# A change to a kernel

A Trainium2 kernel in raw Bass. Each change is traced through the code before it is run; then its result is given, and at the end why.

## The inputs

From the reference program:

~~~python
D_MODEL = 1024
BATCH = 1
SEQ = 512
DEPTH = 2
D_MLSTM = D_MODEL
N_MLSTM_HEADS = 4
MLSTM_HEAD_DIM = D_MLSTM // N_MLSTM_HEADS
D_CONV = D_MODEL
N_CONV_GROUPS = 8
D_MIX = D_MLSTM + D_CONV
D_IN_PROJ = 2 * D_MLSTM + 2 * D_CONV
MLSTM_CONV_K = 4
CONFORMER_CONV_K = 31
CHUNK = 128
D_FF = 4 * D_MODEL
N_ADA = 6
EPS = 1e-6
DEPTH_2 = 1
HEAD_DIM = 64
A_HEADS = 8
A_KV_HEADS = 2
IDX_HEADS = 8
IDX_DIM = 64
TOPK_MAX = 256
B_HEADS = 8
B_KV_HEADS = 2
WINDOW = 128
Q_BLOCK = 128
D_FF_2 = 4 * D_MODEL
ROPE_THETA = 10000.0
RMS_EPS = 1e-6
LN_EPS = 1e-6
A_Q = A_HEADS * HEAD_DIM
A_KV = A_KV_HEADS * HEAD_DIM
IDX_Q = IDX_HEADS * IDX_DIM
B_Q = B_HEADS * HEAD_DIM
B_KV = B_KV_HEADS * HEAD_DIM
SPLIT_SIZES = (A_Q, A_KV, A_KV, IDX_Q, IDX_DIM, IDX_HEADS, B_Q, B_KV, B_KV, D_MODEL, D_MODEL)
D_IN = sum(SPLIT_SIZES)
_drawn_inputs = setup_inputs
def setup_inputs(seed=0):
    out = dict(first_inputs(seed))
    for name, value in second_inputs(seed + 1).items():
        if name != "x":
            out[name + "_2"] = value
    return out
def setup_inputs(seed=0):
    import zlib
    import numpy as np
    out = dict(_drawn_inputs(seed))
    spreads = {}
    factors = {'b_conv_m': 4.332,
     'g_mh': 3.299,
     'b_dw': 3.629,
     'b_cn': 6.398,
     'attn_norm_w_2': 5.682,
     'idx_k_norm_w_2': 8.0,
     'idx_k_norm_b_2': 8.0,
     'sinks_2': 33.28,
     'mlp_norm_w_2': 3.331,
     'final_norm_w_2': 8.011}
    for name, (base, spread) in spreads.items():
        noise = np.random.default_rng([zlib.crc32(name.encode()), seed]).standard_normal(out[name].shape)
        drawn = base * np.exp(spread * noise) if base else spread * noise
        out[name] = __import__('jax').numpy.asarray(drawn.astype(out[name].dtype))
    for name, factor in factors.items():
        out[name] = (out[name] * factor).astype(out[name].dtype)
    return out
~~~

## The kernel

This version passes the check below. Parts that the changes do not touch are left out, as marked.

~~~python
from contextlib import ExitStack
import numpy as np
import concourse.bass as bass
from concourse import mybir
ALU = mybir.AluOpType
ACT = mybir.ActivationFunctionType
F32 = mybir.dt.float32
F32R = mybir.dt.float32r
P = 128
T = 512
D = 1024
NT = D // P
LAYERS = 2
HEADS = 4
BLK = T // P
FF = 4
# ... lines 17 to 36 left out
O_GLU, O_XM, O_V, O_Q, O_K, O_VT, O_Z, O_HEAD, O_OUTH, O_FF = 0, 16, 24, 32, 40, 48, 56, 64, 80, 88
FF_TILES = 16
LAYER_TILES = O_FF + FF * FF_TILES
# ... lines 40 to 47 left out
class Signal:
    def __init__(self, sem, layer=0, group=0):
        self.sem, self.layer, self.group = sem, layer, group
# ... lines 51 to 62 left out
        self.eng, self.sem, self.n, self.loops, self.began = eng, sem, 0, [], []
# ... lines 64 to 67 left out
    def wait(self, n=None):
        v = self.n if n is None else n
        for register, per in self.loops:
            v = register * per + v
        self.eng.wait_ge(self.sem, v)
# ... lines 73 to 133 left out
def layer_plan():
# ... lines 135 to 151 left out
    for g in range(FF):
        plan.hidden_group(O_FF + g * FF_TILES)
    assert len(plan.used) == LAYER_CHUNKS + 1
    return plan
LAYER = layer_plan()
# ... lines 157 to 159 left out
SELECTED = float(np.float32(-3e38))
# ... lines 161 to 171 left out
PAIR_OF = {o + m: p for p, o in enumerate(FIRST_OF) for m in range(2 if p != 2 else 1)}
# ... lines 173 to 187 left out
def second_plan():
    plan = Plan(width={CHUNK_OF[2]: NT * IK})
    plan.quad(FIRST_OF[0])
    for p, o in enumerate(FIRST_OF):
# ... lines 192 to 206 left out
def program(nc, w, out):
    ctx = ExitStack()
    with ctx:
        def sb(name, shape, dt=F32):
            return ctx.enter_context(nc.sbuf_tensor(name, shape, dt))
        def ps(name):
            return ctx.enter_context(nc.psum_tensor(name, [P, T], F32))
        def sem(name):
            return ctx.enter_context(nc.semaphore(name))
# ... lines 216 to 223 left out
        sb("head_room", [P, HEAD_ROOM])
        slots_f, slots_r = [], []
        for k, (start, end) in enumerate(zip(starts, starts[1:])):
            with nc.sbuf_tensor(f"slot{k}_f", [P, end - start], F32) as slot_f:
                slots_f.append(slot_f)
            slots_r.append(sb(f"slot{k}_r", [P, end - start], F32R))
        region_f, region_r = Region(slots_f, starts), Region(slots_r, starts)
        def tile(slot, t, n=T):
            return region_f[:, slot + t * T:slot + t * T + n]
        def tile_r(slot, t):
            return region_r[:, slot + t * T:slot + (t + 1) * T]
        with nc.sbuf_tensor("ring_f", [P, RING, KC, CW], F32) as ring_f:
            pass
        ring_low = sb("ring_low", [P, RING, KC, CW], F32R)
        ring_high = sb("ring_high", [P, RING, KC, CW], F32R)
        X = sb("X", [P, NT, T])
        ident = sb("ident", [P, P])
        ones = sb("ones", [P, P])
# ... lines 242 to 247 stand in the diff
        floor_rows = sb("floor_rows", [P, P])
        sqt = sb("sqt", [P, 2, T])
        va = sb("va", [P, 2, T])
        mod = [sb(f"mod{l}", [P, 48]) for l in range(LAYERS)]
        ada_acc = sb("ada_acc", [P, T])
        scale = sb("scale", [P, 4 * NT])
        shift = sb("shift", [P, 2 * NT])
        cact = sb("cact", [P, NT])
        small = sb("small", [P, 64])
        ident_sums = sb("ident_sums", [P, 2 * HEADS])
        one_gain = sb("one_gain", [P, 2, 2, 2])
        zero = small[:, 0:1]
        bgate = small[0:8, 1:2]
        bgate_all = small[:, 1:2]
        eps_col = small[:, 2:3]
        one_col = small[:, 3:4]
        idle = small[:, 4:5]
# ... lines 265 to 269 left out
        PB = [ps(f"product{i}") for i in range(4)]
        PM = [ps(f"side{i}") for i in range(4)]
# ... lines 272 to 286 left out
        first_rows = [ada_acc[:], sqt[:, 0, :]]
# ... lines 288 to 294 left out
        one_row = ones[0:HEADS, 0:1].to_broadcast([HEADS, T])
# ... lines 296 to 298 left out
        tap = [sqt[:, 0, :], sqt[:, 1, :], va[:, 0, :], va[:, 1, :]]
# ... lines 300 to 314 left out
        LG = [sqt[:, 0, :], sqt[:, 1, :], va[:, 0, :], va[:, 1, :]]
# ... lines 316 to 337 left out
        done = Signal(sem("product_done"), LAYER.used[-1], 2 * FF_CHUNKS)
        head_done = Signal(sem("head_product_done"), 3 * HEADS)
        taken = [Signal(sem(f"product_taken{b}"), LAYER_TILES // 4, FF_TILES // 4) for b in range(4)]
        consts = Signal(sem("constants_ready"))
        x_loaded = Signal(sem("x_loaded"))
        c_loaded = Signal(sem("c_loaded"))
        first_loaded = [Signal(sem(f"first_ada_loaded{k}")) for k in range(ADA_GLU)]
        c_cols = Signal(sem("c_columns"))
        c_act = Signal(sem("c_activated"))
        xt_done = Signal(sem("x_transposed"))
        params_loaded = Signal(sem("params_loaded"), 16 * PARAM_DMAS)
        cols_done = Signal(sem("param_columns_done"), 1)
        ada_loaded = [Signal(sem(f"ada_loaded{b}"), 0, 16 * ADA_GROUP) for b in range(2)]
        ada_used = Signal(sem("ada_used"), 0, ADA_GROUP)
        ada_summed = Signal(sem("ada_summed"), 0, ADA_GROUP)
        ada_cols = Signal(sem("ada_columns"), 0, ADA_GROUP)
        y_sq = Signal(sem("output_squares"), 2 * NT)
# ... lines 355 to 360 stand in the diff
        y_rstd = Signal(sem("output_rstd"), 2)
        y_spread = Signal(sem("output_rstd_spread"), 2)
        x_summed = Signal(sem("residual_squares_summed"), 2)
        x_root = Signal(sem("residual_root"), 2)
        x_rstd = Signal(sem("residual_rstd"), 2)
        x_spread = Signal(sem("residual_rstd_spread"), 2)
        pair_sums = Signal(sem("head_square_sums"), HEADS)
        r_ready = Signal(sem("rstd_ready"))
        x_ready = Signal(sem("x_ready"), 16)
        hv_ready = Signal(sem("h_value_ready"), 16)
        hh_ready = Signal(sem("h_high_ready"), 16)
        hs_ready = Signal(sem("h_split_ready"), 16)
        xmh_ready = Signal(sem("xm_high_ready"), 8)
        c4_ready = Signal(sem("short_conv_ready"), 8)
        xc_ready = Signal(sem("xc_ready"), 8)
        xch_ready = Signal(sem("xc_high_ready"), 8)
        xcs_ready = Signal(sem("xc_split_ready"), 8)
# ... lines 378 to 429 left out
        cols_2 = Signal(sem("second_columns_done"))
# ... lines 431 to 474 left out
        def params_bank(layer):
            return PM[3] if layer else PB[0]
# ... lines 477 to 482 left out
        def spread_bank(t):
            return (PB[2], PB[3], PM[2], PM[3])[t % 4]
# ... lines 485 to 488 left out
        def out_square(b, t):
            return tile(SF if b else SH, t)
        def gained_square(b, t):
            return tile(SB_ if b else SC, t)
        def cross(b, k):
            return tile(SA if b else SD, k)
        def wait(eng, place, signal, n):
            eng.wait_ge(signal.sem, place.value(signal, n))
# ... lines 497 to 509 left out
        def bank(o):
            return PB[o % 4]
        block = ctx.enter_context(nc.Block())
        @block.sync
        def _(sp):
# ... lines 515 to 517 left out
            def load(plan, i, src, dst=None):
# ... lines 519 to 521 left out
                sp.dma_start(slot if dst is None else dst(slot), src).then_inc(loaded[chunk_slot(i)].sem, 16)
# ... lines 523 to 540 left out
            def load_group(plan, i0, first, second, g, after=lambda c: None):
                load_quad(plan, i0, lambda r, c: first(r, c), 0, (g * D, g * D + CW))
                after(3)
                for p in range(2, 4):
                    load_pair(plan, i0 + 2 * p, lambda r, c: first(r, c), 0, g * D + p * CW)
# ... lines 546 to 562 left out
            def load_params(l):
# ... lines 564 to 566 left out
                def param(dst, src):
                    sp.dma_start(dst, src).then_inc(params_loaded.sem, 16)
# ... lines 569 to 576 left out
            for l in range(LAYERS):
# ... lines 578 to 608 left out
                for c, (r0, r1) in enumerate(((0, 2048), (2048, 3072))):
# ... lines 610 to 651 left out
            for r, name in enumerate(("attn_norm_w_2", "mlp_norm_w_2")):
# ... lines 653 to 658 left out
            for p, (col, n) in enumerate(PROJ):
# ... lines 660 to 670 left out
            for c, (b, p) in enumerate(BRANCHES):
# ... lines 672 to 687 left out
        def _(pool):
            pool.memset(ones[:], 1.0).then_inc(pool_sem, 1)
            pool.memset(ident[:], 0.0).then_inc(pool_sem, 1)
# ... lines 691 to 699 left out
            pool.affine_select(out=ident[:], in_=ident[:], compare_op=ALU.not_equal, fill=1.0, base=0,
# ... lines 701 to 718 left out
            def sum_outputs(place, b, t):
# ... lines 720 to 723 left out
                pool.tensor_tensor(out_square(b, 0), out_square(b, 0), out_square(b, t), ALU.add).then_inc(y_sums.sem, 1)
# ... lines 725 to 727 left out
                pool.tensor_tensor(gained_square(b, 0), gained_square(b, 0), gained_square(b, t),
# ... lines 729 to 816 left out
        def _(act):
            steps = Steps(act, act_sem)
            def high_part(place, plan, i):
# ... lines 820 to 824 left out
                act.activation(whole(ring_high[:, s, :, :], n), whole(ring_f[:, s, :, :], n),
                               ACT.Copy).then_inc(high_ready.sem, 1)
            class Ahead:
                def __init__(self, plan, made, first=0):
                    self.plan, self.made, self.first = plan, made, first
                def upto(self, place, n):
                    while self.made < self.first + n:
                        high_part(place, self.plan, self.made)
                        self.made += 1
                def of(self, place, i, last=None):
                    upto = i + AHEAD + 1
                    if last is not None:
                        upto = min(upto, last)
                    self.upto(place, upto - self.first)
            def square_root_next():
                steps.did(act.activation(idle, zero, ACT.Sqrt))
                steps.wait()
            def deviation(place, sums, n, signal, at=0):
                act.activation(root[:, at:at + sums.shape[1]], sums, ACT.Sqrt, bias=eps_col,
                               scale=1.0 / n).then_inc(signal.sem, 1)
            def output_stats(place, b, slot, gain, ready, weights):
                for t in range(NT):
                    if t < CHAINED - 1:
                        weights(t)
                    ready(t)
                    act.activation(out_square(b, t), tile(slot, t), ACT.Square).then_inc(y_sq.sem, 1)
                    if t < CHAINED:
# ... lines 852 to 857 stand in the diff
                weights(NT - 1)
                wait(act, place, x_summed, b + 1)
                deviation(place, x_sums, D, x_root, BLK)
            def split_high(place, n, ahead, move=None, value=lambda t: va[:, t % 2, :], begin=None):
                for t in range(NT):
                    if begin is not None and t == BLK:
                        begin()
                    if t == (0 if begin is None else BLK):
                        ahead.upto(place, AHEAD + 1)
                    wait(act, place, hv_ready, 8 * n + t + 1)
                    if move is not None:
                        ins = act.activation(tile_r(SA, t), value(t), ACT.Identity, bias=move(t))
                    else:
                        ins = act.activation(tile_r(SA, t), value(t), ACT.Copy)
                    ins.then_inc(hh_ready.sem, 1)
                ahead.upto(place, EARLY)
            def mlp_group(place, plan, ahead, i0, o0, stats=None, last=None):
                for t in range(NT):
                    ahead.of(place, i0 + t, last)
                    wait_done(act, place, plan, o0 + t)
                    if t >= 2:
                        wait_taken(act, place, o0 + t - 2)
                    act.activation(sqt[:, t % 2, :], bank(o0 + t)[:], ACT.Relu).then_inc(relu_ready.sem, 1)
                    if t:
                        hidden_high(place, o0, t - 1)
                hidden_high(place, o0, NT - 1)
                if stats is None:
                    ahead.of(place, i0 + FF_CHUNKS - 1 + EARLY - AHEAD, last)
                else:
                    def weights(t):
                        ahead.of(place, i0 + NT + t, last)
                    stats(lambda t: wait_taken(act, place, o0 + NT + t), weights)
            def hidden_high(place, o0, t):
                wait_taken(act, place, o0 + t)
                act.activation(tile_r(SC, t), va[:, t % 2, :], ACT.Copy).then_inc(fh_ready.sem, 1)
            def conv_high(place, t):
                wait(act, place, ca_ready, t + 1)
                act.activation(tile_r(SD, t), tile(SC, t), ACT.Copy).then_inc(cah_ready.sem, 1)
            class Taps:
                def __init__(self):
                    self.made = 0
                def first(self, place):
# ... lines 900 to 916 left out
            for s in range(BLK):
                ins = act.activation(region_f[:, SF + s * D:SF + (s + 1) * D], x_rows[:, s, :], ACT.Square,
                                     accum_out=x_sums[:, s:s + 1])
# ... lines 920 to 922 left out
            def first_rows_out(k):
# ... lines 924 to 926 left out
                act.activation(first_rows[k % 2], PM[0 if k % 2 == 0 else 3][:], ACT.Copy).then_inc(ada_summed.sem, 1)
            for l in range(LAYERS):
# ... lines 929 to 943 left out
                for p in range(4):
                    for t in (2 * p, 2 * p + 1):
                        ahead.of(place, I_GLU + 4 * p + t % 2)
                        if t == 4:
                            taps.first(place)
# ... lines 949 to 965 left out
                for t in range(NT):
# ... lines 967 to 971 left out
                    steps.did(act.activation(xm(t, CONV_M - 1, T), bank(o)[:], ACT.Copy))
                    steps.wait()
                    act.activation(tile_r(SG, t), bank(o)[:], ACT.Copy).then_inc(xmh_ready.sem, 1)
# ... lines 975 to 978 left out
                for hd in range(HEADS):
                    taps.make(place, 1)
                    for t in (2 * hd, 2 * hd + 1):
# ... lines 982 to 987 left out
                        act.activation(xm(t, CONV_M - 1, T), bank(o)[:], ACT.Copy).then_inc(taken[o % 4].sem, 1)
                    for t in (2 * hd, 2 * hd + 1):
                        wait(act, place, xc_ready, t + 1)
                        act.activation(tile_r(SG, t), tile(SF, t), ACT.Copy).then_inc(xch_ready.sem, 1)
                for t in range(NT):
# ... lines 993 to 995 left out
                    act.activation(tile(SH, t), bank(o)[:], ACT.Copy).then_inc(taken[o % 4].sem, 1)
                    if t % 2:
                        taps.make(place, 1)
                for hd in range(HEADS):
                    ahead.of(place, I_K + hd // 2)
                    wait_done(act, place, LAYER, O_K + 2 * hd + 1)
                    for t in (2 * hd, 2 * hd + 1):
                        o = O_K + t
                        act.activation(tile(SG, t), bank(o)[:], ACT.Copy).then_inc(taken[o % 4].sem, 1)
                    taps.make(place, 2)
                for j in range(8):
# ... lines 1007 to 1010 left out
                    for half, signal in ((0, vhalf_ready), (1, taken[o % 4])):
                        hd = 2 * (j % 2) + half
                        at = j // 2 * HEADS + hd
                        act.activation(vtok[:, j // 2, hd * 2 * P:(hd + 1) * 2 * P], bank(o)[:, half * 2 * P:(half + 1) * 2 * P],
                                       ACT.Copy, accum_out=v_sums[:, at:at + 1]).then_inc(signal.sem, 1)
# ... lines 1016 to 1028 left out
                for t in range(NT):
# ... lines 1030 to 1032 left out
                    if t == 2:
                        wait(act, place, acol_done, 1)
                        act.activation(a_cols, PM[1][:, 0:BLK * HEADS], ACT.Copy).then_inc(acol_ready.sem, 1)
# ... lines 1036 to 1054 left out
                def conv_share(t):
                    o = o_outa(t)
                    wait_done(act, place, LAYER, o)
                    act.activation(tile(SA, t), bank(o)[:], ACT.Copy).then_inc(taken[o % 4].sem, 1)
# ... lines 1059 to 1102 left out
                def head_out_high(t):
                    wait(act, place, hy_ready, t + 1)
                    act.activation(tile_r(SF, t), va[:, t % 2, :], ACT.Copy).then_inc(hyh_ready.sem, 1)
# ... lines 1106 to 1114 left out
                with act.Fori(0, FF - 1) as g:
                    steps.enter(g, 0)
                    mlp_group(Place(l, g), LAYER, Ahead(LAYER, I_FF + EARLY), I_FF, O_FF)
                    steps.leave(FF - 1)
                mlp_group(Place(l, FF - 1), LAYER, Ahead(LAYER, I_FF + EARLY), I_FF, O_FF,
# ... lines 1120 to 1123 left out
            def swap(src, dst, signal, quadrants=4):
                for q in range(quadrants):
                    p0, p1 = q * 32, (q ^ 1) * 32
                    act.activation(dst[p0:p0 + 32, :], src[p1:p1 + 32, :], ACT.Copy).then_inc(signal.sem, 1)
            def rope(r):
# ... lines 1129 to 1134 left out
                swap(bank(o), sqt[:, r % 2, :], swapped)
# ... lines 1136 to 1138 left out
            act.activation(ik_raw, bank(U_IK)[0:IK, :], ACT.Copy).then_inc(taken[U_IK % 4].sem, 1)
# ... lines 1140 to 1152 left out
            def token_values(k, o):
                ahead.of(place, CHUNK_OF[PAIR_OF[o]])
                wait_done(act, place, SECOND, o)
                act.activation(relu_s[k], bank(o)[:], ACT.Copy).then_inc(taken[o % 4].sem, 1)
            def values_out(k):
                act.wait_ge(vt_done.sem, k + 1)
                act.activation(VT[k], PM[3][:], ACT.Copy).then_inc(vt_ready.sem, 1)
# ... lines 1160 to 1187 left out
            def scores_out(u):
# ... lines 1189 to 1192 left out
                act.activation(PT[u % 4][:, 0:n], PM[2 + u % 2][:, 0:n], ACT.Copy).then_inc(pt_ready[0].sem, 1)
            def exponents(u):
# ... lines 1195 to 1199 left out
                act.activation(LG[u % 4][:, 0:n], LG[u % 4][:, 0:n], ACT.Exp, bias=neg_max(u), scale=-1.0,
                               accum_out=exp_sum(u)).then_inc(exp_ready.sem, 1)
# ... lines 1202 to 1206 left out
            def output_out(wd):
# ... lines 1208 to 1210 left out
                if wd < 4:
                    act.activation(ot_part(region_r, B_HIGH, wd), src, ACT.Copy).then_inc(ot_high.sem, 1)
                else:
                    act.activation(ot_part(region_f, OUT_A, wd), src, ACT.Copy).then_inc(taken[o % 4].sem, 1)
            def gate_out(t):
                o = u_gate(t)
                wait_done(act, place, SECOND, o)
                act.activation(tile(SF, t), bank(o)[:], ACT.Copy).then_inc(taken[o % 4].sem, 1)
# ... lines 1219 to 1243 left out
            for t in range(4):
                act.activation(tile_r(SA, t), region_f[:, OUT_A + t * T:OUT_A + (t + 1) * T],
                               ACT.Copy).then_inc(ot_rounded.sem, 1)
# ... lines 1247 to 1249 left out
            for t in range(NT):
# ... lines 1251 to 1256 left out
                act.activation(tile_r(SH, t), va[:, t % 2, :], ACT.Copy).then_inc(mix_high.sem, 1)
            def rows_out(t):
                wait(act, place, xt_done, NT + t + 1)
                act.activation(XT[:, :, t * P:(t + 1) * P], PM[t % 4][:].rearrange("p (s c) -> p s c", s=BLK),
                               ACT.Copy).then_inc(x_ready.sem, 1)
            square_root_next()
            for t in range(NT):
# ... lines 1264 to 1266 left out
                act.activation(tile_r(SA, t), X[:, t, :], ACT.Identity, scale=gain).then_inc(hh_ready.sem, 1)
# ... lines 1268 to 1274 left out
            def square_sums(k, s, part, signal):
                at = s % 2 * D // 2 if part.shape[1] < D else 0
                return act.activation(squares_2[:, at:at + part.shape[1]], part, ACT.Square,
                                      accum_out=square_cols(k)[:, s:s + 1]).then_inc(signal.sem, 1)
            with act.Fori(0, FF - 1) as g:
                steps.enter(g, 0)
                mlp_group(Place(LAYERS, g), SECOND, Ahead(SECOND, J_FF + EARLY), J_FF, U_FF)
# ... lines 1282 to 1297 left out
            mlp_group(Place(LAYERS, FF - 1), SECOND, Ahead(SECOND, J_FF + EARLY), J_FF, U_FF, last_rows, J_FF + FF_CHUNKS)
        @block.vector
        def _(dve):
            steps = Steps(dve, dve_sem)
            pending = []
            def ada_take():
                while pending:
                    place, k, dst = pending.pop()
                    wait(dve, place, ada_cols, k + 1)
                    settled(dve)
                    if k < ADA_UNITS:
                        steps.did(dve.tensor_copy(dst, PM[1][:, 0:4]))
                    else:
                        steps.did(dve.tensor_reduce(dst, PM[1][:].rearrange("p (c k) -> p c k", c=4),
                                                    mybir.AxisListType.X, ALU.add))
            def ada_unit(place, k, dst, slot=SG):
# ... lines 1314 to 1338 left out
                pending.append((place, k, dst))
# ... lines 1340 to 1353 left out
            def normalise(place, gain, move, last_gains):
                wait(dve, place, r_ready, 1)
                def value(t):
                    if t >= 2:
                        wait(dve, place, hs_ready, t - 1)
                    dve.scalar_tensor_tensor(va[:, t % 2, :], X[:, t, :], gain(t), rb,
# ... lines 1360 to 1372 left out
            def residual_product(place, b, slot, gain, t):
                k = t if t >= CHAINED else min(t, 1)
                ins = dve.scalar_tensor_tensor(cross(b, k), PM[2][:], gain(t), tile(slot, t), ALU.mult, ALU.mult)
                if t >= CHAINED:
                    ins.then_inc(cross_ready.sem, 1)
                    return
                steps.did(ins)
                if t == 0:
                    return
                steps.wait()
                ins = dve.tensor_tensor(cross(b, 0), cross(b, 0), cross(b, 1), ALU.add)
                if t < CHAINED - 1:
                    steps.did(ins)
                else:
                    ins.then_inc(cross_ready.sem, 1)
            def residual_beside(place, b, t):
                if t > CHAINED:
                    wait(dve, place, cross_ready, 3 * b + t - CHAINED + 1)
# ... lines 1391 to 1396 stand in the diff
                steps.did(dve.tensor_tensor(one_gain[:, b, :, 1], g, g, ALU.mult))
            def boundary(place, b, slot, n, gain, gain_next, move):
                sums, beside = PM[3], PB[2]
                v, q, u = (beside[:, k * BLK:(k + 1) * BLK] for k in range(3))
                by_kind = sums[:, 0:2 * BLK].rearrange("p (s k) -> p k s", k=2)
                r_out, r_x, w = inv_cols[:, 0:BLK], inv_cols[:, BLK:2 * BLK], root[:, 2 * BLK:3 * BLK]
                x0 = 8 * (b + 1)
                def scaled(t):
                    steps.did(dve.tensor_tensor(passing(t), tile(slot, t), rb_out, ALU.mult))
                def moved(t):
                    dve.scalar_tensor_tensor(X[:, t, :], passing(t), gain(t), X[:, t, :], ALU.mult,
                                             ALU.add).then_inc(x_ready.sem, 1)
                def value(t):
                    wait(dve, place, x_ready, x0 + t + 1)
                    dve.scalar_tensor_tensor(passing(t), X[:, t, :], gain_next(t), rb,
                                             ALU.mult, ALU.mult).then_inc(hv_ready.sem, 1)
                def low(t):
# ... lines 1414 to 1429 left out
                steps.did(dve.scalar_tensor_tensor(u, PB[1][:, 0:BLK], 2.0, w, ALU.mult, ALU.add))
# ... lines 1431 to 1454 left out
            def hidden(place, o0, k0, amid=None):
# ... lines 1456 to 1459 left out
                for t in range(NT):
# ... lines 1461 to 1463 left out
                    dve.scalar_tensor_tensor(va[:, t % 2, :], bank(o0 + t)[:], 0.0, sqt[:, t % 2, :],
# ... lines 1465 to 1470 left out
            def mlp_group(place, plan, o0, k0, between=None, first=None, final=None, amid=None):
                hidden(place, o0, k0, amid)
                wait(dve, Place(place.layer), y_cleared, 1)
                settled(dve)
                for t in range(NT):
                    if between is not None and t % 2 == 0:
                        between(t // 2)
                    o = o0 + NT + t
                    if first is not None:
                        first(t)
                    wait_done(dve, place, plan, o)
                    dve.tensor_tensor(tile(SE, t), bank(o)[:], tile(SE, t), ALU.add).then_inc(taken[o % 4].sem, 1)
                    if final is not None:
                        wait_taken(dve, place, o)
                        final(t)
            def conv_pair(place, t0, taps, weight, src, dst, bias, signal, counted, begin=0, end=None, beside={}):
                end = taps if end is None else end
                steps.wait()
                for k in range(begin, end):
                    if k in beside:
                        beside[k]()
                    for t in (t0, t0 + 1):
                        wk = cols[:, weight + k * NT + t:weight + k * NT + t + 1]
                        running = PM[2 + t % 2][:]
                        sum_in = tile(dst, t) if k == begin else running
                        sum_out = tile(dst, t) if k == end - 1 else running
# ... lines 1497 to 1515 left out
            steps.did(dve.tensor_scalar(neg_ident, ident[0:HEADS, 0:HEADS], -1.0, None, ALU.mult))
            steps.did(dve.tensor_tensor(gate_pick, ident[:, 0:8], ident[:, 40:48], ALU.add))
            for at in (80, 120):
                steps.wait()
                steps.did(dve.tensor_tensor(gate_pick, gate_pick, ident[:, at:at + 8], ALU.add))
            steps.did(dve.tensor_tensor(row_pick[:], ident[:, 0:8], ident[:, 32:40], ALU.add))
            for at in (64, 96):
                steps.wait()
                steps.did(dve.tensor_tensor(row_pick[:], row_pick[:], ident[:, at:at + 8], ALU.add))
# ... lines 1525 to 1532 left out
            for t in range(NT):
                wait(dve, Place(), xt_done, t + 1)
                dve.tensor_copy(X[:, t, :], PB[t % 4][:]).then_inc(x_ready.sem, 1)
# ... lines 1536 to 1539 left out
            for l in range(LAYERS):
# ... lines 1541 to 1553 left out
                def gate_gain(dst, m, g):
                    steps.did(dve.tensor_tensor(scale[:, dst * NT:(dst + 1) * NT], md[:, m * NT:(m + 1) * NT],
# ... lines 1556 to 1762 left out
                    dve.tensor_tensor(tile_r(SG, t), va[:, t % 2, :], tile_r(SF, t).bitcast(F32),
                                      ALU.subtract).then_inc(hys_ready.sem, 1)
                for t in range(NT):
                    if t >= 2:
                        wait(dve, place, hys_ready, t - 1)
                    dve.tensor_tensor(va[:, t % 2, :], tile(SG, t), PM[t // 2][:], ALU.mult).then_inc(hy_ready.sem, 1)
                    if t:
                        head_low(t - 1)
                head_low(NT - 1)
                for t in range(NT):
                    o = O_OUTH + t
                    if t % 2 == 0 and ADA_GLU + t // 2 < ADA_UNITS:
                        modulation(ADA_GLU + t // 2, SB_)
                    residual_beside(place, 0, t)
                    if l == 0 and t == 6:
                        ada_take()
                        add_bias(24, 40)
# ... lines 1780 to 1785 stand in the diff
                    wait_taken(dve, place, o)
                    residual_product(place, 0, SA, lambda u: scale[:, NT + u:NT + u + 1], t)
                boundary(place, 0, SA, 1, lambda t: scale[:, NT + t:NT + t + 1],
                         lambda t: scale[:, 2 * NT + t:2 * NT + t + 1], lambda t: shift[:, NT + t:NT + t + 1])
                with dve.Fori(0, FF - 1) as g:
                    per_group = DVE_GROUP if l == 0 else 0
                    steps.enter(g, per_group)
                    inner = Place(l, g)
                    def between(n):
                        ada_unit(inner, ADA_UNITS + n, mod[1][:, bass.ds(g * (4 * ADA_GROUP) + 4 * n, 4)])
                    mlp_group(inner, LAYER, O_FF, 0, between if l == 0 else None)
                    ada_take()
                    steps.leave(FF - 1)
                inner = Place(l, FF - 1)
                def late_unit(n):
                    if l == 0:
                        ada_unit(inner, ADA_UNITS + n, md[:, 4 * LATE_UNITS[n]:4 * LATE_UNITS[n] + 4])
                def last_between(n):
                    if l == 0 and n == 0:
                        ada_take()
# ... lines 1806 to 1813 stand in the diff
                    dve.wait_ge(cols_2.sem, 1)
                    steps.did(dve.tensor_copy(cols[:, 0:2 * NT], PM[0][:, 0:2 * NT]))
                    steps.did(dve.tensor_scalar(neg_sink, PM[0][:, 2 * NT:3 * NT], -1.0, None, ALU.mult))
                    steps.wait()
                    boundary(place, 1, SE, 0, lambda t: scale[:, 3 * NT + t:3 * NT + t + 1],
                             lambda t: cols[:, t:t + 1], None)
                else:
                    boundary(place, 1, SE, 0, lambda t: scale[:, 3 * NT + t:3 * NT + t + 1],
                             lambda t: scale[:, t:t + 1], lambda t: shift[:, t:t + 1])
            place = Place(LAYERS)
            wait(dve, place, hs_ready, NT)
            def rope(r, dst):
                o = ROPED[r]
                v, s = va[:, r % 2, :], sqt[:, r % 2, :]
                dve.wait_ge(swapped.sem, 4 * (r + 1))
                if r >= 2:
                    dve.wait_ge(roped.sem, ROPE_SUMS[r - 2])
                dve.tensor_tensor(v, bank(o)[:], C4, ALU.mult).then_inc(taken[o % 4].sem, 1)
# ... lines 1832 to 1834 left out
                for to, p0, p1 in dst:
# ... lines 1836 to 1906 left out
            def logits(u):
# ... lines 1908 to 1910 left out
                if wd < 4:
                    mask = mask_own if qb == 0 else mask_pair
                    first = neg_sink[:, h:h + 1]
                else:
                    mask = mask_own if qb == 0 else AM[qb][:, 0:n]
                    first = -SELECTED
# ... lines 1917 to 1919 left out
                if wd < 4:
                    dve.tensor_copy(LG[u % 4][:, n:n + 1], first).then_inc(sink_ready.sem, 1)
                dve.tensor_tensor_reduce(LG[u % 4][:, 0:n], PM[u % 2][:, 0:n], mask, -1.0 / 8, first,
# ... lines 1923 to 1984 left out
            for t in range(NT):
                o = U_OUT + t
                wait_done(dve, place, SECOND, o)
                dve.tensor_tensor(X[:, t, :], bank(o)[:], X[:, t, :], ALU.add).then_inc(taken[o % 4].sem, 1)
                wait_taken(dve, place, o)
                wait(dve, place, hh_ready, NT + t + 1)
                dve.scalar_tensor_tensor(tile_r(SB_, t), X[:, t, :], cols[:, NT + t:NT + t + 1],
# ... lines 1992 to 2009 left out
            with dve.Fori(0, FF - 1) as g:
                steps.enter(g, 0)
                inner = Place(LAYERS, g)
                hidden(inner, U_FF, 0)
                for n in range(2 * BLK):
                    add_rows(inner, n, lambda o, s: wait_done(dve, inner, SECOND, o))
                steps.leave(FF - 1)
            inner = Place(LAYERS, FF - 1)
            hidden(inner, U_FF, 0)
            for n in range(BLK):
                add_rows(inner, n, lambda o, s: wait_done(dve, inner, SECOND, o))
            dve.wait_ge(rope_loaded.sem, 16 * 9)
            for s in range(BLK):
                wait_taken(dve, inner, U_FF + NT + s)
# ... lines 2024 to 2027 left out
            for n in range(BLK, 2 * BLK):
                add_rows(inner, n, lambda o, s: dve.wait_ge(rows_done.sem, s + 1))
# ... lines 2030 to 2040 left out
        def _(pe):
# ... lines 2042 to 2045 left out
            def use_chunk(place, plan, i, jobs, need=None, width=P, amid=None):
                wait(pe, place, low_ready, plan.split(i))
                s = chunk_slot(i)
                for at, (o, parts, start, stop) in enumerate(jobs):
# ... lines 2050 to 2053 left out
                    for n, (kk, c, (hs, ls), k) in enumerate(parts):
# ... lines 2055 to 2087 left out
            def token_sums(sums, squares, start, stop):
                for s in range(BLK):
                    ins = pe.matmul(sums[:, s:s + 1], squares[:, s * P:(s + 1) * P], ones[:, 0:1],
                                    start=start and s == 0, stop=stop and s == BLK - 1)
                return ins
            def spread(dst, columns):
                for s in range(BLK):
                    ins = pe.transpose(dst[:, s * P:(s + 1) * P], columns[:, s:s + 1].to_broadcast([P, P]), ident[:])
                return ins
            def quarter_sums(dst, q, r, squares, start, stop):
                return pe.matmul(dst[32 * q:32 * q + 32, 0:P], one_hot[:, 7 - r:39 - r], squares, start=start, stop=stop)
            def quarter_spread(dst, q, r):
                rows_q = slice(32 * q, 32 * q + 32)
                return pe.matmul(dst, row_pick[rows_q, r:r + 1].to_broadcast([32, P]), inv_cols[rows_q, :],
                                 start=True, stop=True)
            def keep_busy(side, n):
                for _ in range(n):
                    pe.matmul(side[:], ident[:], ones[:, 0:1].to_broadcast([P, T]), start=True, stop=True)
            def narrow(dst, at, step, src, moving, start=False, stop=False):
                n = moving.shape[1]
                for s in range(BLK):
                    c = at + step * s
# ... lines 2110 to 2122 stand in the diff
                    ins = narrow(PM[3], 0, 2, out_square(b, t), one_gain[:, b, t - CHAINED, :], stop=last)
                    if last:
                        ins.then_inc(y_summed.sem, 1)
                    wait(pe, place, cross_ready, 3 * b + t - CHAINED + 2)
                    ins = narrow(PB[1], 0, 1, cross(b, t), ones[:, 0:1], stop=last)
                ins.then_inc(cross_summed.sem, 1)
                wait(pe, place, y_rstd, b + 1)
                spread(PM[1], inv_cols[:, 0:BLK]).then_inc(y_spread.sem, 1)
                keep_busy(PB[0], 1)
                wait(pe, place, x_rstd, b + 1)
                spread(PM[2], inv_cols[:, BLK:2 * BLK]).then_inc(x_spread.sem, 1)
                keep_busy(PB[0], 3)
            def params_columns(place, l):
                wait(pe, place, params_loaded, 16 * PARAM_DMAS)
                settled(pe)
                for r, n in ((0, V_BCN + NT), (1, P), (2, P), (3, (CONV_C - 28) * NT)):
                    ins = pe.transpose(params_bank(l)[:, r * P:r * P + n], rows[l][0:n, r, :], ident[0:n, 0:n])
# ... lines 2140 to 2154 left out
            def ada_columns(place, k):
                wait(pe, place, ada_summed, k + 2)
                for c in range(4):
                    part = ada_acc[:, c * P:(c + 1) * P]
                    if k < ADA_UNITS:
                        ins = pe.matmul(PM[1][:, c:c + 1], part, ones[:, 0:1], start=True, stop=True)
                    else:
                        ins = pe.transpose(PM[1][:, c * P:(c + 1) * P], part, ident[:])
                ins.then_inc(ada_cols.sem, 1)
            def mlp_group(place, plan, i0, o0, k0, between=None, amid=None, early=lambda p: None):
                h = Need(lambda k: wait(pe, place, hs_ready, 8 + k + 1))
                use_quad(place, plan, i0, o0, (SA, SB_), h)
                early(1)
                for p in range(2, 4):
                    use_pair(place, plan, i0 + 2 * p, o0 + 2 * p, (SA, SB_), h)
                    early(p)
                f = Need(lambda k: wait(pe, place, fs_ready, k0 + k + 1))
                for p in range(4):
                    use_pair(place, plan, i0 + 8 + 2 * p, o0 + NT + 2 * p, (SC, SD), f, amid if p == 3 else None)
                    if between is not None:
                        between(p)
            pe.wait_ge(consts.sem, 1)
            pe.wait_ge(c_loaded.sem, 16)
            pe.transpose(PM[0][:, 0:NT], c_rows, ident[0:NT, 0:NT]).then_inc(c_cols.sem, 1)
            for t in range(NT):
# ... lines 2180 to 2183 left out
                for s in range(BLK):
                    ins = pe.transpose(PB[t % 4][:, s * P:(s + 1) * P], x_rows[:, s, t * P:(t + 1) * P], ident[:])
                ins.then_inc(xt_done.sem, 1)
            for l in range(LAYERS):
# ... lines 2188 to 2230 left out
                def value_transposes(j):
# ... lines 2232 to 2235 left out
                    for q in range(4):
                        ins = pe.transpose(bank(O_VT + j)[:, q * P:(q + 1) * P],
                                           xm(4 * (j % 2) + q, CONV_M - 1 + j // 2 * P, P), ident[:])
                    ins.then_inc(vtr_done.sem, 1)
                moved = 0
                for i, kinds in ((I_GATE, (0, 1)), (I_GATE + 1, (2,))):
                    wait_loaded(pe, place, i)
                    weights = gate_weights(ring_f[:, chunk_slot(i), :, :], 2 * len(kinds))
                    for a, kind in enumerate(kinds):
# ... lines 2245 to 2262 left out
                def conv_mean(t):
# ... lines 2264 to 2271 left out
                    pe.matmul(PM[t % 2][:], ones[:], tile(SC, t), start=True, stop=True).then_inc(cmean.sem, 1)
# ... lines 2273 to 2289 left out
                for s in range(BLK):
                    ins = pe.transpose(PM[1][:, s * HEADS:(s + 1) * HEADS], a_row[:, s * P:(s + 1) * P],
                                       ident[0:HEADS, 0:HEADS])
# ... lines 2293 to 2418 left out
                for p in range(4):
                    use_half(place, LAYER, I_OUT + 8 + 2 * p, O_OUTH + 2 * p, (SF, SG), 0, y)
                    if l == 0 and p:
                        ada_columns(place, ADA_GLU + p - 1)
                    use_half(place, LAYER, I_OUT + 8 + 2 * p, O_OUTH + 2 * p, (SF, SG), 1, y,
                             (lambda: chained_sums(place, 0)) if p == 3 else None)
                    if l == 0 and p == 1:
                        params_columns(Place(1), 1)
                boundary(place, 0)
                def between_in(inner):
                    def between(p):
                        ada_columns(inner, ADA_UNITS + p)
                    return between if l == 0 else None
                with pe.Fori(0, FF - 1) as g:
                    mlp_group(Place(l, g), LAYER, I_FF, O_FF, 0, between_in(Place(l, g)))
                inner = Place(l, FF - 1)
                def late_columns(p):
                    if l == 0 and p in (1, 3):
                        ada_columns(inner, ADA_UNITS + p // 2)
                mlp_group(inner, LAYER, I_FF, O_FF, 0, None, lambda: chained_sums(place, 1), late_columns)
                if l == LAYERS - 1:
                    pe.wait_ge(params_2.sem, 16 * 5)
                    pe.transpose(PM[0][:, 0:2 * NT], rows_2, ident[0:2 * NT, 0:2 * NT])
                    pe.matmul(PM[0][:, 2 * NT:3 * NT], ones[0:1, :], sink_row, start=True, stop=True).then_inc(cols_2.sem, 1)
                boundary(place, 1)
            place = Place(LAYERS)
            need = Need(lambda k: wait(pe, place, hs_ready, k + 1))
            def values(k):
                o = (U_AV, U_BV)[k]
                wait_taken(pe, place, o)
                if k:
                    pe.wait_ge(vt_ready.sem, k)
                for s in range(BLK):
                    ins = pe.transpose(PM[3][:, s * P:(s + 1) * P], relu_s[k][:, s * P:(s + 1) * P], ident[:])
                ins.then_inc(vt_done.sem, 1)
            def index_scores(u):
                qb, h = u // IH + 1, u % IH
                b = h % 2 * HD
                if u == 0:
                    pe.wait_ge(ik_ready.sem, 2)
                if u >= 2:
                    pe.wait_ge(score_relu.sem, u - 1)
# ... lines 2461 to 2467 left out
            for p, (col, n) in enumerate(PROJ[:P_GATE]):
# ... lines 2469 to 2490 left out
                if p == 3:
                    wait_taken(pe, place, U_IK)
                    for s in range(BLK):
                        ins = pe.transpose(PM[0][:, s * IH:(s + 1) * IH], ik_raw[HD:IK, s * P:(s + 1) * P],
                                           ident[HD:IK, HD:IK])
                    ins.then_inc(ik_sums.sem, 1)
                    pe.matmul(PM[1][0:HD, :], ones[0:HD, 0:HD], ik_raw[0:HD, :], start=True, stop=True).then_inc(ik_sums.sem, 1)
                if p == 4:
                    pe.wait_ge(ik_squared.sem, 1)
                    pe.matmul(PM[2][0:HD, :], ones[0:HD, 0:HD], ik_tmp, start=True, stop=True).then_inc(ik_sums.sem, 1)
# ... lines 2501 to 2519 left out
            def transposes(u):
# ... lines 2521 to 2525 left out
                for s in range(unit_keys(u) // P):
                    ins = pe.transpose(PM[2 + u % 2][:, s * P:(s + 1) * P], LG[u % 4][:, s * P:(s + 1) * P], ident[:])
# ... lines 2528 to 2545 left out
            def side_job(n, parts=range(KC)):
                if n < GATE_JOBS:
                    wd, kh, m = n // 4, n // 2 % 2, n % 2
                    o, i = u_gate(2 * wd + m), CHUNK_OF[P_GATE + wd] + kh
                    first, last, need_of = kh == 0, kh == 1, lambda kk: None
                    operands = [(tile_r(SA, KC * kh + kk), tile_r(SB_, KC * kh + kk)) for kk in range(KC)]
                else:
# ... lines 2553 to 2555 left out
                    first, last, need_of = True, True, lambda kk: None if b else split_a(kk)
# ... lines 2557 to 2560 left out
                for kk in parts:
                    if kk == 0:
                        wait(pe, place, low_ready, SECOND.split(i))
                        if first:
                            wait_bank(pe, place, o)
                    need_of(kk)
                    ins = product(bank(o)[:], ring_high[:, s, kk, m * P:(m + 1) * P], ring_low[:, s, kk, m * P:(m + 1) * P],
                                  *operands[kk], first and kk == 0, last and kk == KC - 1)
# ... lines 2569 to 2591 left out
            def token_rows(*tiles):
                for t in tiles:
# ... lines 2594 to 2596 left out
                    for s in range(BLK):
                        ins = pe.transpose(PM[t % 4][:, s * P:(s + 1) * P], X[:, t, s * P:(s + 1) * P], ident[:])
# ... lines 2599 to 2650 left out
~~~

## The check

Each version is built for the chip and then run in the instruction-level simulator with its race detector on. The run must end, and the outputs must be finite and agree with the reference within bounds. A version can fail by a data race, a semaphore race, a deadlock, NaN or inf, wrong values, a read of memory that it has not written, or a refusal by the build. The simulator fills memory that was never written with NaN and refuses most reads of bytes that still belong to an earlier tile. The race detector takes semaphore waits and drains, with what follows from them, as order. Queue order serves between TensorE's matmuls and transposes, except in the row-tile case below; on another engine it does not order a compute instruction's write after an earlier compute instruction's read, whatever the distance. It also counts as data races, when nothing orders them, two engines on one PSUM bank and 32-partition quadrant, reads included; two matmuls from different row tiles of one tiling mode into one bank and quadrant; and two Pool instructions in which different Q7 cores both read or both write the same 16 partitions, the cores being counted from each operand's start partition. A wait on an engine's compute instruction covers its earlier compute instructions. Most reads of SBUF or PSUM bytes last written under another tensor's name are refused, padding included.

## Change 1, to the kernel above

~~~diff
--- before.py
+++ after.py
@@ -242,6 +242,7 @@
         upper = sb("upper", [P, P])
         param_cols = [sb(f"cols{l}", [P, T]) for l in range(LAYERS)]
         root = sb("root", [P, P])
+        chain_cols = sb("chain_cols", [P, 3 * BLK])
         inv_cols = sb("inv_cols", [P, P])
         one_hot = sb("one_hot", [P, 39])
         row_pick = sb("row_pick", [P, 8])
@@ -355,6 +356,8 @@
         yg_sq = Signal(sem("gained_squares"), 2 * CHAINED)
         y_sums = Signal(sem("output_square_sums"), 4 * (CHAINED - 1))
         cross_ready = Signal(sem("residual_products"), 2 * 3)
+        turned = Signal(sem("chained_squares_turned"), 2 * 3)
+        chain_ready = Signal(sem("chained_columns_ready"), 2 * 3)
         y_summed = Signal(sem("output_summed"), 2)
         cross_summed = Signal(sem("residual_products_summed"), 2)
         y_root = Signal(sem("output_root"), 2)
@@ -852,6 +855,12 @@
                         act.activation(gained_square(b, t), tile(slot, t), ACT.Square, scale=gain(t)).then_inc(yg_sq.sem, 1)
                     if CHAINED - 1 <= t < NT - 1:
                         weights(t)
+                    if t == NT - 2:
+                        wait(act, place, turned, 3 * b + 1)
+                        for s in range(BLK):
+                            ins = act.activation(sqt[:, 0, s * P:(s + 1) * P], PB[1][:, s * P:(s + 1) * P], ACT.Copy,
+                                                 accum_out=chain_cols[:, 2 * BLK + s:2 * BLK + s + 1])
+                        ins.then_inc(chain_ready.sem, 1)
                 square_root_next()
                 wait(act, place, y_summed, b + 1)
                 deviation(place, y_totals, D, y_root)
@@ -1391,6 +1400,12 @@
                 elif t:
                     steps.wait()
                 steps.did(dve.tensor_copy(PM[2][:], X[:, t, :]))
+            def chained_columns(place, b):
+                for k, bank_k in enumerate((PB[0], PM[0])):
+                    wait(dve, place, turned, 3 * b + 2 + k)
+                    by_token = chain_cols[:, 0:2 * BLK].rearrange("p (s k) -> p k s", k=2)[:, k, :]
+                    dve.tensor_reduce(by_token, bank_k[:].rearrange("p (s c) -> p s c", s=BLK), mybir.AxisListType.X,
+                                      ALU.add).then_inc(chain_ready.sem, 1)
             def gain_columns(b, dst):
                 steps.wait()
                 g = scale[:, dst * NT + CHAINED:(dst + 1) * NT]
@@ -1780,6 +1795,8 @@
                         pre_hidden()
                     if l == 0 and t == 4:
                         take_params(Place(1))
+                    if t == NT - 1:
+                        chained_columns(place, 0)
                     wait_taken(dve, place, o_outa(t))
                     wait_done(dve, place, LAYER, o)
                     dve.tensor_tensor(tile(SA, t), bank(o)[:], tile(SA, t), ALU.add).then_inc(taken[o % 4].sem, 1)
@@ -1806,8 +1823,12 @@
                         add_bias(40, 48)
                         post_hidden()
                         pre_mixer(mod[1], param_cols[1])
+                def before_last(t):
+                    residual_beside(place, 1, t)
+                    if t == NT - 1:
+                        chained_columns(place, 1)
                 late_unit(0)
-                mlp_group(inner, LAYER, O_FF, 0, last_between, first=lambda t: residual_beside(place, 1, t),
+                mlp_group(inner, LAYER, O_FF, 0, last_between, first=before_last,
                           amid=lambda: late_unit(1),
                           final=lambda t: residual_product(place, 1, SE, lambda u: scale[:, 3 * NT + u:3 * NT + u + 1], t))
                 if l == LAYERS - 1:
@@ -2110,13 +2131,20 @@
                     ins = pe.matmul(dst[:, c:c + n], src[:, s * P:(s + 1) * P], moving, start=start and s == 0,
                                     stop=stop and s == BLK - 1)
                 return ins
+            def turn_sums(dst, squares):
+                for s in range(BLK):
+                    ins = pe.transpose(dst[:, s * P:(s + 1) * P], squares[:, s * P:(s + 1) * P], ident[:])
+                ins.then_inc(turned.sem, 1)
             def chained_sums(place, b):
+                wait(pe, place, cross_ready, 3 * b + 1)
+                turn_sums(PB[1], cross(b, 0))
                 wait(pe, place, y_sums, 2 * (CHAINED - 1) * (b + 1))
-                narrow(PM[3], 0, 2, out_square(b, 0), ones[:, 0:1], start=True)
-                narrow(PM[3], 1, 2, gained_square(b, 0), ones[:, 0:1])
-                wait(pe, place, cross_ready, 3 * b + 1)
-                narrow(PB[1], 0, 1, cross(b, 0), ones[:, 0:1], start=True)
+                turn_sums(PB[0], out_square(b, 0))
+                turn_sums(PM[0], gained_square(b, 0))
             def boundary(place, b):
+                wait(pe, place, chain_ready, 3 * (b + 1))
+                pe.matmul(PM[3][:, 0:2 * BLK], ident[:], chain_cols[:, 0:2 * BLK], start=True, stop=False)
+                pe.matmul(PB[1][:, 0:BLK], ident[:], chain_cols[:, 2 * BLK:3 * BLK], start=True, stop=False)
                 for t in range(CHAINED, NT):
                     last = t == NT - 1
                     wait(pe, place, y_sq, NT * b + t + 1)
~~~

### Trace

**Step 1. The hunks.**
- Allocation: `chain_cols`, [P, 3*BLK] = 12 fp32 columns, 48 bytes per partition.
- Signals: `turned` and `chain_ready`, six counts per layer each.
- ACT `output_stats`: at t == NT-2 = 6, wait for `turned` 3b+1, then four Copies PB[1] -> `sqt[:, 0]` with `accum_out` into chain_cols 8..11, then one `chain_ready`.
- DVE `chained_columns`: two reduces, PB[0] and PM[0], into chain_cols 0..7, one `chain_ready` each.
- DVE calls at t == 7: in the output product loop (b=0) and through `before_last` (b=1).
- PE `chained_sums`: the narrow matmuls become transposes into PB[1], PB[0], PM[0], one `turned` each. `boundary` opens with a wait for `chain_ready` 3(b+1) and two identity matmuls into PM[3][:, 0:8] and PB[1][:, 0:4].

**Step 2. What is CHAINED, and do the counts fit?** `cross_ready` has 3 per boundary: one at t == CHAINED-1 and one for each t >= CHAINED. `one_gain[:, b, t - CHAINED, :]` has two entries, so CHAINED = 6 and NT = 8. `turned` gets 3 per boundary from PE alone. ACT waits for 3b+1, DVE for 3b+2 and 3b+3. `chain_ready` gets one from ACT and two from DVE. The only wait is for 3(b+1), which needs all three, so which engine came first cannot matter. For b=1, ACT and DVE increment only after turned 4 and 5, which PE issues after its earlier wait for 3. No wait can be met by differing sets of increments.

**Step 3. Are PB[0] and PB[1] free when PE turns into them?** For b=0 the tiles are 80+t; `bank(o)` is PB[o % 4], so t=4 is PB[0], t=5 PB[1], t=6 PB[2], t=7 PB[3]. For b=1 the tile is O_FF+16g+8+t, again bank t % 4. PE first does `wait(pe, place, cross_ready, 3 * b + 1)`. DVE gives that count in `residual_product` at t=5, after its sums from banks 0 and 1 for t=4 and 5. A wait on an engine's compute instruction covers its earlier compute instructions, so both reads are ordered before the transposes. The last two products use PB[2] and PB[3]. Closed by that wait.

**Step 4. Operands.** The transposes are fp32, SBUF squares against `ident`, into [128,128] column blocks of one bank. The DVE reduce has one PSUM input and an SBUF fp32 output of [P, 4] with step 2: `p (s k) -> p k s` at k gives columns 0,2,4,6 or 1,3,5,7. That agrees with the old `narrow(PM[3], 0, 2, ...)` and `(PM[3], 1, 2, ...)`. Row sums of the transposed block are sums over the feature partitions per token, which the old matmul with `ones` formed. The identity matmul then puts chain_cols into PSUM unchanged.

**Step 5. Accumulation flags.** The identity matmul into PM[3][:, 0:8] has `start=True`, which by the Trainium skill's PSUM page clears has_written over the bank and sets it for the written columns; the later narrow calls with start False add. PB[1] likewise, columns 0..3. The transposed data elsewhere in PB[1] is not summed. PE passes `chain_ready` first, so ACT's reads of PB[1] and DVE's of PB[0] are finished before the start matmul and before `keep_busy(PB[0], 1)`. Columns 0..11 of chain_cols are all written before they are read.

**Step 6. Can the new ACT wait stall the weights PE needs?** ACT stops at t=6 after `weights(6)`, which makes chunks ahead of i0+NT+6 by AHEAD. PE reaches `amid` within the p == 3 pair, chunks i0+14 and i0+15. The first transpose needs only DVE's t=5 count. `ahead.of` makes upto i + AHEAD + 1 chunks, so chunk i0+14 is made and, with AHEAD of at least 1, i0+15. AHEAD and the exact place of `amid` are left out, but no cycle shows. Turns 2 and 3 need the pool's `y_sums`, fed by squares for t <= 5, which ACT issued before its wait. DVE at t=7 waits for these turns before `wait_done`, which PE meets without DVE.

**Step 7. ACT's scrap output in `sqt[:, 0]`.** For b=1 the last reader is DVE in `hidden`; `hidden_high(place, o0, NT - 1)` waits for taken of o0+7 before the statistics begin. The earlier users for b=0 lie partly in unprinted lines; the next ones, the ReLU writes, follow on ACT itself behind the wait in `square_root_next`, which covers the Copies. Nothing fails in the printed part.

**Step 8. Who else touches PM[0]?** For b=0, `PM[t // 2]` is read by DVE at t=0,1 of the `hy_ready` loop, before `cross_ready`, so it is ordered. For b=1, the PE code after the final `mlp_group` reads:
`if l == LAYERS - 1:` `pe.wait_ge(params_2.sem, 16 * 5)` `pe.transpose(PM[0][:, 0:2 * NT], rows_2, ...)` and `pe.matmul(PM[0][:, 2 * NT:3 * NT], ...)`, and only then `boundary(place, 1)`.
Before the change nothing in the chained sums used PM[0]. Now `turn_sums(PM[0], gained_square(b, 0))` runs in `amid`, and DVE reads that bank whole.

**Step 9. Is there an order between DVE's reduce of PM[0] and that transpose?** At l=1, b=1, PE order is: transposes (turned 4, 5, 6), the rest of the p == 3 products for t=6 and 7, the `params_2` wait, the write to PM[0][:, 0:16], the write to columns 16..23, then `boundary` with `wait(chain_ready, 6)`. DVE: for t=7, `residual_beside`, wait turned 5, reduce PB[0], wait turned 6, reduce PM[0], then `wait_done(o0+15)`. The reduce's completion is carried by `chain_ready`, which PE waits for only in `boundary`, after the overwrite. Could another PE wait carry it? `wait_bank` for the last tiles would concern t=2 and 3, taken long before. The `fs_ready` counts precede the output products. `low_ready` concerns weight chunks, and `params_2` counts DMAs; neither printed wait names a DVE event past t=7's reduce. `done` of tile 15 is a PE event that DVE itself awaits only after the reduce. The remaining lines of `use_chunk` and the DMA issue of `rows_2` are left out and not guessed at.

**Step 10. What follows.** DVE reads all 512 columns of PM[0] on all partitions while PE may write columns 0..23 there: an unordered write after read on the same bytes, and two engines on one PSUM bank and quadrant. The products for two tiles lie between in time, so the values may well come out right; the detector takes waits as order, not time. At l=0 the `if` is skipped, so the conflict appears only in the last layer.

**Step 11. Weighing.** Counts, banks PB[0], PB[1], PM[3], arithmetic and progress close. The PM[0] reuse before `boundary(place, 1)` in the second layer does not: no printed wait orders it. A stall is possible only through unprinted details. The forecast is a data race on PM[0] between the DVE reduce and the PE transpose of `rows_2`.

Verdict before the run: it fails with a data race (chance of passing: 8 in 100).

### Result

The version failed with a data race.

~~~text
PsumBankConflict: PSUM bank conflict (core 0): DVE READ(side0) and the earlier PE WRITE(side0) both use PSUM bank 4, partitions 0-31, and nothing orders them: the earlier instruction is PE instruction #6480 and engine DVE is only synchronized with PE instructions through #6466.
Prior Instruction I-15146 :  PE Matmult out=[dt.float32@side0_set+16:[[512, 128], [1, 8]]] in=[dt.float32@slot7_f_set+1892:[[4096, 1], [1, 8]], dt.float32@ones_set:[[128, 1], [1, 128]]] start_tensor_calc=True stop_tensor_calc=True tile_size=(32, 128) tile_position=(0, 0)  update:S[second_columns_done]++1
Current Instruction I-8001 : DVE TensorReduce wait:S[chained_squares_turned]>=12 out=[dt.float32@chain_cols_set+1:[[12, 128], [2, 4]]] in=[dt.float32@side0_set:[[512, 128], [128, 4], [1, 128]]] op=AluOpType.add axis=AxisListType.X  update:S[chained_columns_ready]++1
~~~

## Trying a fix

Steps 8 to 11 found this. side0 is PM[0]; `chained_squares_turned` >= 12 marks DVE's second reduce at l=1, b=1. PE #6480 is the `sink_row` matmul, and DVE is synchronized only through #6466. Before touching PM[0], PE must wait for that reduce's `chain_ready`.

~~~diff
--- before.py
+++ after.py
@@ -2467,4 +2467,5 @@
                 if l == LAYERS - 1:
                     pe.wait_ge(params_2.sem, 16 * 5)
+                    wait(pe, place, chain_ready, 3 * 2)
                     pe.transpose(PM[0][:, 0:2 * NT], rows_2, ident[0:2 * NT, 0:2 * NT])
                     pe.matmul(PM[0][:, 2 * NT:3 * NT], ones[0:1, :], sink_row, start=True, stop=True).then_inc(cols_2.sem, 1)
~~~

The count of 6 in a layer needs both DVE reduces and ACT's copies for b=1, so the PM[0] reads end before PE's transpose and matmul. `boundary(place, 1)` waits for the same count next, and DVE asks for `cols_2` only after its reduces, so no new cycle appears. The last layer's boundary may still hide a second fault, but the same code has already run in the first layer, which makes that unlikely. Chance of passing: 88 in 100.

The patched version passed the check.

The patched version passed, not run on a chip, so the missing order was the fault met. The pass does not test each hunk alone. The wait cures it, keeping the whole change. A count of 6 also takes in ACT's `PB[1]` copies, which `boundary` awaits next anyway. The wait could also stand before `pe.wait_ge(params_2.sem, 16 * 5)`.

## Why change 1 failed

The rule is the check's, and the PSUM page agrees: two engines on one PSUM bank and quadrant need an order. Before the change these writes were safe because the chained sums did not touch the bank. A run on a chip could go wrong where the accesses meet: hardware does not arbitrate, raises `PSUM_COLLISION` and mostly returns wrong data to colliding readers. A write landing first would also replace turned values in columns 0 to 23 before the reduce reads them.

The trace in hindsight. Step 9 decided it, with the bank, the pair of engines and the missing wait.

Step 10 is false in "The products for two tiles lie between in time": the ids leave 13 instructions between #6466 and #6480, one of them the `rows_2` transpose, too few for two tiles' products, which take at least 16 matmuls. Its "the values may well come out right" lacks support, since the message lists the PE write as the earlier access.

Step 6 rested on the left-out AHEAD and place of `amid`; the patched version's pass settles that no stall follows. Step 7 left unprinted readers of `sqt` open; the pass settles them for the simulator. No second fault showed.

To carry over. When a change moves partial results into a PSUM bank that another engine then reads, check each later access to that bank from any engine but the reader, and each later write by the reader itself over the bytes it read, conditional last-layer code included, for a wait, direct or through other waits (or, for the reader's own write, an explicit drain), that orders it after the reader's last read.
